# A change to a kernel

A Trainium2 kernel in raw Bass. Each change is traced through the code before it is run; then its result is given, and at the end why.

## The inputs

From the reference program:

~~~python
D_MODEL = 1024
BATCH = 1
SEQ = 1024
DEPTH = 2
DEC_BATCH = 8
DEC_SEQ = 16
PAST_LEN = 512
CHUNK = 64
META = 16
N_A_LAYERS = DEPTH // 2
N_B_LAYERS = DEPTH - N_A_LAYERS
A_HEADS = 4
A_DQK = D_MODEL // (2 * A_HEADS)
A_DV = D_MODEL // A_HEADS
A_QK = A_HEADS * A_DQK
A_V = A_HEADS * A_DV
A_IN = 2 * A_QK + 2 * A_V + 2 * A_HEADS
B_HEAD_DIM = 64
B_Q_HEADS = D_MODEL // B_HEAD_DIM
B_KV_HEADS = 4
B_GROUP = B_Q_HEADS // B_KV_HEADS
WINDOW = 128
WINDOW_CHUNKS = WINDOW // CHUNK
ROPE_THETA = 10000.0
D_FF = -(-8 * D_MODEL // (3 * 256)) * 256
EPS = 1e-6
F_BIAS_LO = 3.0
F_BIAS_HI = 6.0
kernel_name = 'yoco_mlstm_swa_sink_stream_step'
_drawn_inputs = setup_inputs
def setup_inputs(seed: int = 0) -> dict:
    key = jax.random.key(seed)
    ks = jax.random.split(key, 32)
    nrm = lambda k, shape, s: jax.random.normal(k, shape, jnp.float32) * s
    gain = lambda k, shape: 1.0 + 0.02 * jax.random.normal(k, shape, jnp.float32)
    f_bias = jnp.linspace(F_BIAS_LO, F_BIAS_HI, A_HEADS, dtype=jnp.float32)[None, :]
    a_b_gate = jnp.concatenate([nrm(ks[20], (N_A_LAYERS, A_HEADS), 0.1),
                                f_bias + nrm(ks[21], (N_A_LAYERS, A_HEADS), 0.1)], axis=-1)
    return {
        'x_prompt': nrm(ks[0], (BATCH, SEQ, D_MODEL), 1.0),
        'x_sample': nrm(ks[1], (DEC_BATCH, DEC_SEQ, D_MODEL), 1.0),
        'state_c': nrm(ks[2], (DEC_BATCH, N_A_LAYERS, A_HEADS, A_DQK, A_DV), 0.1),
        'state_n': nrm(ks[3], (DEC_BATCH, N_A_LAYERS, A_HEADS, A_DQK), 0.5),
        'state_m': nrm(ks[4], (DEC_BATCH, N_A_LAYERS, A_HEADS), 0.5),
        'cache_meta_k': nrm(ks[5], (DEC_BATCH, META, B_KV_HEADS, B_HEAD_DIM), 1.0),
        'cache_meta_v': nrm(ks[6], (DEC_BATCH, META, B_KV_HEADS, B_HEAD_DIM), 1.0),
        'cache_win_k': nrm(ks[7], (DEC_BATCH, WINDOW, B_KV_HEADS, B_HEAD_DIM), 1.0),
        'cache_win_v': nrm(ks[8], (DEC_BATCH, WINDOW, B_KV_HEADS, B_HEAD_DIM), 1.0),
        'meta_tokens': nrm(ks[9], (META, D_MODEL), 1.0),
        'norm_mix': gain(ks[10], (DEPTH, D_MODEL)),
        'norm_ffn': gain(ks[11], (DEPTH, D_MODEL)),
        'w_gate_up': nrm(ks[12], (DEPTH, D_MODEL, 2 * D_FF), D_MODEL ** -0.5),
        'w_down': nrm(ks[13], (DEPTH, D_FF, D_MODEL), D_FF ** -0.5),
        'a_w_in': nrm(ks[14], (N_A_LAYERS, D_MODEL, A_IN), D_MODEL ** -0.5),
        'a_b_gate': a_b_gate,
        'a_g_head': gain(ks[15], (N_A_LAYERS, A_V)),
        'a_w_out': nrm(ks[16], (N_A_LAYERS, A_V, D_MODEL), A_V ** -0.5),
        'g_kv': gain(ks[17], (D_MODEL,)),
        'w_kv': nrm(ks[18], (D_MODEL, 2 * B_KV_HEADS * B_HEAD_DIM), D_MODEL ** -0.5),
        'b_w_q': nrm(ks[19], (N_B_LAYERS, D_MODEL, B_Q_HEADS * B_HEAD_DIM), D_MODEL ** -0.5),
        'b_sinks': nrm(ks[22], (N_B_LAYERS, B_Q_HEADS), 0.5),
        'b_w_o': nrm(ks[23], (N_B_LAYERS, B_Q_HEADS * B_HEAD_DIM, D_MODEL), (B_Q_HEADS * B_HEAD_DIM) ** -0.5),
        'g_final': gain(ks[24], (D_MODEL,)),
    }
def setup_inputs(seed=0):
    import zlib
    import numpy as np
    out = dict(_drawn_inputs(seed))
    spreads = {}
    factors = {'norm_ffn': 3.058,
     'a_g_head': 4.907,
     'g_kv': 8.095,
     'b_sinks': 25.877,
     'g_final': 8.077,
     'cache_meta_k': 8.0,
     'cache_meta_v': 8.0}
    for name, (base, spread) in spreads.items():
        noise = np.random.default_rng([zlib.crc32(name.encode()), seed]).standard_normal(out[name].shape)
        drawn = base * np.exp(spread * noise) if base else spread * noise
        out[name] = __import__('jax').numpy.asarray(drawn.astype(out[name].dtype))
    for name, factor in factors.items():
        out[name] = (out[name] * factor).astype(out[name].dtype)
    return out
~~~

## The kernel

This version passes the check below. Parts that the changes do not touch are left out, as marked.

~~~python
from contextlib import ExitStack
import numpy as np
import concourse.bass as bass
from concourse import mybir
from concourse.alu_op_type import AluOpType as ALU
F32 = mybir.dt.float32
F32R = mybir.dt.float32r
ACT = mybir.ActivationFunctionType
AX_X = mybir.AxisListType.X
ds = bass.ds
P = 128
D = 1024
KD = D // P
META, SEQ, NB, TS = 16, 1024, 8, 16
NS = NB * TS
T = META + SEQ + NS
T_S = META + SEQ
TOK_ALL = [(0, 400), (400, 384), (784, 384)]
TOK_REAL = [(META + 384 * c, 384) for c in range(3)]
HA, DQK, DV = 4, 128, 256
# ... lines 21 to 23 left out
CHUNK, WINDOW, PAST = 64, 128, 512
EPS = 1e-6
SCORE_SCALE = HD ** -0.5
MCH = 128
# ... lines 28 to 41 left out
def _build(nc, a, ctx, upto):
# ... lines 43 to 47 left out
        return nc.alloc_sbuf_tensor_at(name, shape, dt, offset=offset), offset + (n + 31) // 32 * 32
    def sb(name, shape, dt=F32):
        t, base[0] = at(name, shape, dt, base[0])
        return t
# ... lines 52 to 79 left out
    psum = ctx.enter_context(nc.psum_tensor("psum", [P, 8, 512], F32))
# ... lines 81 to 85 left out
    S = dict(locals())
# ... lines 87 to 89 left out
class Ffn:
    def __init__(self, nc, a, s, name, layer, gain, parity, base, early, tok, before=None):
# ... lines 92 to 116 left out
        self.after = {x: self.z[x] + n for x, n in counts.items()}
# ... lines 118 to 144 left out
    def weight_hi(self, act, p):
        r = self.raw_of(p)
        act.wait_ge(self.w_loaded[r], self.z["w_loaded"][r] + 16 * (p // 2 + 1))
        act.activation(self.s["wh"][:, self.slot(p), :], self.s["raw"][:, r, :], ACT.Copy).then_inc(self.w_hi, 1)
# ... lines 149 to 165 left out
    def x_split(self, act, c):
        s = self.s
        t0, nt = self.tok[c]
        for k in range(KD):
            act.activation(s["xh"][:, k, t0:t0 + nt], s["h"][:, k, t0:t0 + nt], ACT.Copy,
                           scale=s["gains"][:, self.gain, k:k + 1]).then_inc(self.x_hi, 1)
    def squares(self, act, c):
        t0, nt = self.tok[c]
# ... lines 174 to 179 left out
    def sums(self, eng, c):
        t0, nt = self.tok[c]
        acc = self.acc[:, t0:t0 + nt]
        for k in range(1, KD):
# ... lines 184 to 187 left out
            eng.tensor_tensor(acc, acc, self.sq[:, n % 2, 0:nt], ALU.add).then_inc(self.x_sum, 1)
    def x_low(self, dve, c, k):
        s = self.s
        t0, nt = self.tok[c]
        dve.wait_ge(self.x_hi, self.z["x_hi"] + 8 * c + k + 1)
        dve.scalar_tensor_tensor(s["xl"][:, k, t0:t0 + nt], s["h"][:, k, t0:t0 + nt], s["gains"][:, self.gain, k:k + 1],
                                 s["xh"][:, k, t0:t0 + nt].bitcast(F32), ALU.mult, ALU.subtract).then_inc(self.x_lo, 1)
    def scalar(self, act, x_free, h_ready):
        s, tok = self.s, self.tok
        h, xh, gains, psum = s["h"], s["xh"], s["gains"], s["psum"]
# ... lines 198 to 263 left out
        psum, xh, xl, wh, wl, weight_tile = s["psum"], s["xh"], s["xl"], s["wh"], s["wl"], s["weight_tile"]
# ... lines 265 to 271 left out
        def gate_up(p, c, bank, entering=False):
# ... lines 273 to 360 left out
    def vector(self, dve, after=None):
        s, tok = self.s, self.tok
        h, xh, xl, gains, psum, rstd = s["h"], s["xh"], s["xl"], s["gains"], s["psum"], s["rstd"]
# ... lines 364 to 377 left out
        def product(n2, c, evac):
# ... lines 379 to 382 left out
            dve.tensor_tensor(x, x, self.gate[:, n2 % 2, t0:t0 + nt], ALU.mult).then_inc(self.hid, 1)
# ... lines 384 to 434 left out
class Mid:
# ... lines 436 to 439 left out
        self.psum, self.ident, self.gains, self.rstd = (s[x] for x in ("psum", "ident", "gains", "rstd"))
# ... lines 441 to 450 left out
        self.last = [max(g for g, x in enumerate(self.groups) if x[0] == p) for p in range(self.NP_W)]
# ... lines 452 to 463 left out
        self.st, place = at("mid_stats", [P, 2, 8, 4], F32, place)
# ... lines 465 to 479 left out
        self.rows = (row0, row1, row2)
# ... lines 481 to 492 left out
        self.after = {x: n if x == "w_loaded" else n + counts.get(x, 0) for x, n in self.z.items()}
# ... lines 494 to 529 left out
        t0 = (T_S if dec else META) + CHUNK * (d if dec else i)
# ... lines 531 to 584 left out
    def weight_scale(self, pool, p):
        pool.wait_ge(self.w_loaded[self.raw_of(p)], self.z["w_loaded"][self.raw_of(p)] + self.loads_before(p))
        v = self.raw[:, self.raw_of(p), :].rearrange("p (k n) -> p k n", k=KD)
        pool.tensor_tensor(v, v, self.gains[:, 3 if p % 6 < 2 else 4, :].unsqueeze(2).to_broadcast([P, KD, P]),
                           ALU.mult).then_inc(self.w_scaled, 1)
    def weight_hi(self, act, p):
# ... lines 591 to 604 left out
        act.activation(self.wh[:, self.wslot[p], :], self.raw[:, self.raw_of(p), :], ACT.Copy).then_inc(self.w_hi, 1)
# ... lines 606 to 611 left out
    def sync(self, sp):
# ... lines 613 to 619 left out
        with nc.allow_non_contiguous_dma("sinks"):
            for j in range(2):
                sp.dma_start(self.sink[CHUNK * j:CHUNK * j + CHUNK, 0, :], sinks[0:1, j, :].to_broadcast([CHUNK, 8]))\
                    .then_inc(self.first_ld, 16)
                for b in range(4):
                    q = 2 * TS * b + TS * j
                    sp.dma_start(self.sinkd[q:q + TS, 0, :], sinks[0:1, j, :].to_broadcast([TS, 8])).then_inc(self.first_ld, 16)
# ... lines 627 to 637 left out
        def store_rows(pair, x, items):
# ... lines 639 to 641 left out
            for j in items:
                sp.wait_ge(self.rowc, k + j + 1)
                if j == 0:
                    sp.dma_start(a[m][0].rearrange("t h d -> t (h d)")[:, cols], self.rows[0][0:META, :])\
                        .then_inc(self.row_st[0], 16)
                    if x == 1:
                        sp.wait_ge(self.x_sum, self.z["x_sum"] + 22)
                        for mp in range(2):
                            for hf in range(2):
                                q = CHUNK * mp + 32 * hf
                                sp.dma_start(self.vm[q:q + META, pair, HD * hf:HD * hf + HD],
                                             self.rows[0][0:META, HD * hf:HD * hf + HD]).then_inc(self.vml, 16)
# ... lines 654 to 656 left out
                else:
                    for b in range(NB):
                        sp.dma_start(a[d][b, WINDOW - TS:WINDOW].rearrange("t h d -> t (h d)")[:, cols],
                                     self.rows[2][TS * b:TS * b + TS, :]).then_inc(self.row_st[2], 16)
# ... lines 661 to 710 left out
    def gpsimd(self, pool):
        def sums(c):
            t0, nt = TOK_ALL[c]
            acc = self.acc[:, t0:t0 + nt]
            for k in range(1, KD):
# ... lines 716 to 719 left out
                pool.tensor_tensor(acc, acc, self.sq[:, n % 2, 0:nt], ALU.add).then_inc(self.x_sum, 1)
# ... lines 721 to 779 left out
    def scalar(self, act):
        f = self.f
        psum, flat = self.psum, self.flat
        def x_split(c):
            t0, nt = TOK_ALL[c]
            act.wait_ge(f.dn_evac, 24 * (f.passes - 1) + 8 * (c + 1))
            for k in range(KD):
                act.activation(self.xh[:, k, t0:t0 + nt], self.h[:, k, t0:t0 + nt], ACT.Copy).then_inc(self.x_hi, 1)
# ... lines 788 to 811 left out
        def step_hi(z):
# ... lines 813 to 815 left out
            act.activation(self.xh[:, 4:8, t0:t0 + CHUNK], self.ogt[:, z % 2], ACT.Copy).then_inc(self.shi, 1)
        def meta_v_rden(z):
# ... lines 818 to 826 left out
            act.activation(self.rb[:], flat[:, RD:RD + 2 * P], ACT.Copy).then_inc(self.pmc, 1)
# ... lines 828 to 841 left out
        def chunk_hi(c):
            t0, nt = TOK_REAL[c]
            act.wait_ge(self.og_ld[c], 16)
            act.activation(self.xh[:, 0:4, t0:t0 + nt], self.xl[:, 0:4, t0:t0 + nt].bitcast(F32), ACT.Copy).then_inc(self.chi, 1)
# ... lines 846 to 886 left out
    def bank(self, g):
        return g if g < 6 else g % 3
    def tensor(self, pe):
        f = self.f
        psum, flat, ident = self.psum, self.flat, self.ident
# ... lines 892 to 1009 left out
        def values(z):
# ... lines 1011 to 1023 left out
            else:
# ... lines 1025 to 1029 left out
                for mp in range(2):
                    rows = slice(CHUNK * mp, CHUNK * mp + CHUNK)
# ... lines 1032 to 1056 left out
        t0, nt = TOK_ALL[c]
# ... lines 1058 to 1069 left out
    def vector(self, dve):
        psum, flat = self.psum, self.flat
        def tables(c):
# ... lines 1073 to 1078 left out
            for x in (self.cosr, self.sinr):
                dve.tensor_tensor(x[:, t0:t0 + nt], x[:, t0:t0 + nt], r, ALU.mult).then_inc(self.rst, 1)
        def leave(g):
            dve.wait_ge(self.done, g + 1)
            if g >= self.NPROJ:
# ... lines 1084 to 1086 left out
                dve.tensor_tensor(x, x, psum[:, self.bank(g), 0:nt], ALU.add).then_inc(self.evac, 1)
# ... lines 1088 to 1095 left out
            if n % 6 == 1:
                dst = self.kv[:, 1, t0:t0 + nt] if n == 1 else self.stg[:, t0:t0 + nt]
                dve.tensor_tensor(dst, psum[:, self.bank(g), 0:nt], self.rstd[:, t0:t0 + nt], ALU.mult).then_inc(self.evac, 1)
            else:
                dve.tensor_tensor(self.stg[:, t0:t0 + nt], psum[:, self.bank(g), 0:nt], self.cosr[:, t0:t0 + nt], ALU.mult).then_inc(self.rope, 1)
        def leave_rope(g):
# ... lines 1102 to 1107 left out
            dve.tensor_tensor(self.swp[:, 0:nt], self.swp[:, 0:nt], self.sinr[:, t0:t0 + nt], ALU.mult).then_inc(self.rope, 1)
            dve.wait_ge(self.rope, 2 * k)
            x = self.stg[:, t0:t0 + nt]
            if n < 2 or n >= 6:
                dst = self.kv[:, 0, t0:t0 + nt] if n == 0 else x
                dve.tensor_tensor(dst, x, self.swp[:, 0:nt], ALU.add).then_inc(self.evac, 1)
# ... lines 1114 to 1124 left out
        def place_rows(pair, x, items):
            k = 3 * (2 * pair + x)
            for j in items:
# ... lines 1128 to 1134 left out
                dve.tensor_copy(self.rows[j][0:n, :], flat[0:n, o:o + P]).then_inc(self.rowc, 1)
# ... lines 1136 to 1169 left out
        def maxima(z):
# ... lines 1171 to 1173 left out
            pairs = lambda x: x.rearrange("p (hf mp) -> p mp hf", mp=2)
# ... lines 1175 to 1181 left out
            dve.scalar_tensor_tensor(units(st[:, u, 1, :]), units(st[:, u, 0, :]), -SCORE_SCALE,
                                     pairs(sink[:, 1, 4 * pair:4 * pair + 4]), ALU.mult, ALU.min).then_inc(self.neg, 1)
            dve.wait_ge(self.neg, z + 1)
            dve.tensor_tensor(units(st[:, u, 4, :]), pairs(sink[:, 0, 4 * pair:4 * pair + 4]), units(st[:, u, 1, :]), ALU.add)\
                .then_inc(self.dsk, 1)
        def denominators(z):
# ... lines 1188 to 1190 left out
            dve.tensor_tensor(self.st[:, u, 6, :], self.st[:, u, 3, :], self.st[:, u, 5, :], ALU.add).then_inc(self.den, 1)
# ... lines 1192 to 1198 left out
        for g in range(self.NG):
# ... lines 1200 to 1214 left out
            if g == 6:
                dve.wait_ge(self.first_ld, 16 * 12)
                dve.tensor_scalar(self.sink[:, 1, :], self.sink[:, 0, :], -1.0, None, ALU.mult).then_inc(self.rst, 1)
                dve.tensor_scalar(self.sinkd[:, 1, :], self.sinkd[:, 0, :], -1.0, None, ALU.mult).then_inc(self.rst, 1)
# ... lines 1219 to 1230 left out
def front(nc, a, s):
    at, sem, psum, ident, ones, h = s["at"], s["sem"], s["psum"], s["ident"], s["ones"], s["h"]
# ... lines 1233 to 1236 left out
    E1 = DV + 1
    place = [s["x_end"]]
    def sb(name, shape, dt=F32):
        t, place[0] = at("fr_" + name, shape, dt, place[0])
        return t
    CW = 400
    tmp = sb("tmp", [P, 4, CW])
    dgt, _ = at("fr_diag", [P, 4, P], F32, place[0])
    grow, _ = at("fr_small_rows", [6 * KD + NB * HA, P], F32, place[0] + 4 * P * 4)
    hnc = sb("hn_loaded", [P, 2, CW])
    n_in, n_out, n_rows = sb("n_in", [P, NB, HA]), sb("n_out", [P, NB * HA + HA]), sb("n_rows", [NB * HA + HA, P])
    col = sb("cols", [P, 10, 2, HA])
    ssx = sb("sums_x", [P, 10])
    small = sb("small", [P, 2, 8])
    bg = sb("gate_bias", [HA, 2])
    sm = sb("state_m", [HA, NB])
    shared = place[0]
    exb = sb("exp", [P, 2, T])
    sib = sb("state_scale", [P, 2, T])
    qkv = sb("qkv", [P, 2, 4, MCH])
    CS = sb("decode_state", [P, NB, E1])
    C = sb("state", [P, 2, E1])
    va = sb("v_ones", [P, 2, E1])
    kw = sb("k_weighted", [P, 2, MCH])
    pr = sb("weights", [P, 2, MCH])
    qs = sb("q_scaled", [P, 2, MCH])
# ... lines 1263 to 1270 stand in the diff
    place[0] = shared + 2 * T * 4
    bb, mm, t1, keep, nm = (sb(x, [HA, T]) for x in ("cumulated", "stabiliser", "t1", "keep", "neg_m"))
    rows = sb("rows", [36, T])
# ... lines 1274 to 1281 left out
    for hd in range(HA):
# ... lines 1283 to 1287 left out
    last_group = [max(g for g, (n, c) in enumerate(groups) if n == t) for t in range(NT)]
    first_group = [min(g for g, (n, c) in enumerate(groups) if n == t) for t in range(NT)]
    S0, HG = 18, 12
    O0, OUT0 = first_group[17], first_group[25]
# ... lines 1292 to 1300 stand in the diff
        return None, None
    def stores_on(t, upto):
        return sum(1 for g in range(upto + 1) if g % 4 == t and tiles[groups[g][0]][0] in ("q", "k", "v", "o")
# ... lines 1304 to 1322 left out
    ktd, vsd, numd, updd, backd = (sem("fr_pe_" + x) for x in ("k_turned", "v_scores", "num", "update", "h_turned"))
    kwd, ssq, hsd = (sem("fr_act_" + x) for x in ("k_weighted", "squares", "h_turned"))
    vad, prd, qsd, aden, den, rden, msd, facd, hnd, cup = (sem("fr_dve_" + x) for x in (
# ... lines 1326 to 1330 left out
    kwmd, csp, csu = sem("fr_act_seq_k"), sem("fr_pe_seq_update"), sem("fr_dve_seq_state")
    cs_ld, cs_st, c_st = sem("fr_states_loaded"), sem("fr_states_stored"), sem("fr_c_stored")
# ... lines 1333 to 1344 left out
    CH = list(TOK_ALL)
    XT = [("meta", 0, META)] + [("prompt", META + P * i, P) for i in range(8)] + [("sample", T_S, P)]
# ... lines 1347 to 1349 left out
    with nc.Block() as block:
        @block.sync
        def _(sp):
            def load_x(i):
                kind, t0, n = XT[i]
                src = {"meta": a["meta_tokens"], "sample": a["x_sample"].rearrange("b t d -> (b t) d")}.get(kind)
                if src is None:
# ... lines 1357 to 1371 left out
            def store_tmp(g):
# ... lines 1373 to 1379 left out
                elif kind == "o" and n - 17 < SPILL:
# ... lines 1381 to 1396 left out
            def load_rows(hd):
                u = hd % 2
                if hd >= 2:
                    sp.wait_ge(csu, NB * (hd - 1))
# ... lines 1401 to 1404 left out
                sp.dma_start(sib[:, u, :], row_d[1, hd].rearrange("(x t) -> x t", x=1).to_broadcast([P, T]))\
                    .then_inc(si_ld[u], 16)
            def load_qkv(e):
# ... lines 1408 to 1415 left out
                sp.dma_start(qkv[:, e % 2, :, 0:n], qkv_d[hd, :, :, t0:t0 + n].rearrange("j p t -> p j t"))\
                    .then_inc(qkv_ld[e % 2], 16)
            def load_states(hd):
                if hd:
                    sp.wait_ge(cs_st, 16 * hd)
                sp.dma_start(CS[:, :, 0:DV], a["state_c"][:, 0, hd].rearrange("b d e -> d b e")).then_inc(cs_ld, 16)
            def store_states(hd):
                sp.wait_ge(csu, NB * (hd + 1))
                sp.dma_start(a["c_s"][:, 0, hd].rearrange("b d e -> d b e"), CS[:, :, 0:DV]).then_inc(cs_st, 16)
            def store_c(hd):
                sp.wait_ge(cup, 9 * (hd + 1))
                sp.dma_start(a["c_p"][0, 0, hd], C[:, hd % 2, 0:DV]).then_inc(c_st, 16)
# ... lines 1428 to 1443 left out
            for w, c in (("win_k_s", "cache_win_k"), ("win_v_s", "cache_win_v")):
                sp.dma_start(a[w][:, 0:WINDOW - TS], a[c][:, TS:WINDOW]).then_inc(wcopy, 16)
            for g in range(NG + 1):
# ... lines 1447 to 1459 left out
                if g == 12:
                    sp.wait_ge(rd, 5)
                    with nc.allow_non_contiguous_dma("small"):
                        sp.dma_start(a["m_p"].rearrange("b a h -> h (a b)"), mm[:, T_S - 1:T_S]).then_inc(m_out, 16)
                        sp.dma_start(a["m_s"].rearrange("b a h -> h (a b)"), mm[:, T_S + TS - 1:T:TS]).then_inc(m_out, 16)
# ... lines 1465 to 1478 left out
                if st is not None:
# ... lines 1480 to 1491 left out
                        store_hn(10 * hd + 9)
                        store_states(hd)
                    if st == 3 and hd:
# ... lines 1495 to 1501 stand in the diff
                if g == O0 + 3 * SPILL + 3:
                    for t in range(4):
                        sp.wait_ge(tst[t], 16 * stores_on(t, O0 + 3 * SPILL - 1))
# ... lines 1505 to 1507 left out
                    sp.wait_ge(c_st, 16 * HA)
# ... lines 1509 to 1520 left out
        def _(act):
            for n, g in enumerate((a["norm_mix"][0], a["a_g_head"][0], a["norm_ffn"][0], a["g_kv"],
# ... lines 1523 to 1528 left out
            def w_split(n):
# ... lines 1530 to 1532 left out
                act.activation(wh[:, slot_of(n), :], raw[:, n % 2, :], ACT.Copy).then_inc(w_hi, 1)
            def x_squares(c):
                act.wait_ge(x_in[c], 16 * len(CHUNK_X[c]))
                for i in CHUNK_X[c]:
# ... lines 1537 to 1539 left out
                    act.activation(psum[0:n, NBK[0]:NBK[1] + 1, :].rearrange("p b c -> p (b c)"), xin[0:n, i, :], ACT.Square,
                                   accum_out=ssx[0:n, i:i + 1]).then_inc(sqd, 1)
            def x_split(c, src, gain, base):
                t0, nt = CH[c]
                for k in range(KD):
                    act.activation(xh[:, k, t0:t0 + nt], src[:, k, t0:t0 + nt], ACT.Copy,
                                   scale=1.0 if gain is None else gains[:, gain, k:k + 1]).then_inc(xhi, 1)
            def x_root(c):
                t0, nt = CH[c]
                act.wait_ge(tot, CHUNK_X[c][-1] + 1)
                act.activation(rstd[:, t0:t0 + nt], psum[:, UB, 0:nt], ACT.Sqrt, scale=1.0 / D,
                               bias=epsc[:, 0:1]).then_inc(root, 1)
            def exps(hd, lo, hi):
                u = hd % 2
                for st in range(lo, hi):
                    t0, n = STEPS[st]
                    act.activation(exb[0:n, u, t0:t0 + n], exb[0:n, u, t0:t0 + n], ACT.Exp,
                                   bias=col[0:n, st, 0, hd:hd + 1]).then_inc(exa, 1)
            def back(e):
# ... lines 1559 to 1565 left out
                act.activation(hs[:, e % 2, :, 0:n],
                               psum[:, KB, P:3 * P].rearrange("p (j t) -> p j t", j=2)[:, :, 0:n], ACT.Copy)\
                    .then_inc(hsd, 1)
            def squares(e):
# ... lines 1570 to 1574 left out
                act.activation(junk[0:n, :], psum[0:n, NBK[e % 2], 0:DV], ACT.Square, scale=small[0:n, e % 2, 2:3],
                               accum_out=small[0:n, e % 2, 3:4]).then_inc(ssq, 1)
            def weighted(e):
# ... lines 1578 to 1580 left out
                act.wait_ge(exm, 4 * hd + (1 if st == 0 else 2 if st < 5 else 3))
                if e >= 2:
                    act.wait_ge(updd, e - 1)
                last = t0 + n - 1
# ... lines 1585 to 1596 stand in the diff
            act.wait_ge(gnd, 2)
            act.wait_ge(placed, 8)
            x_split(0, h, 0, 0)
            w_split(1)
# ... lines 1601 to 1612 left out
            act.activation(t1[:], t1[:], ACT.Exp, scale=-1.0).then_inc(ra, 1)
# ... lines 1614 to 1619 left out
            act.activation(rows[32:32 + HA, :], mm[:], ACT.Exp, scale=-1.0).then_inc(ra, 1)
            w_split(5)
            for g in range(15, NG + 1):
# ... lines 1623 to 1627 left out
                if st is not None:
# ... lines 1629 to 1631 left out
                    if st >= 2:
                        back(e - 2)
                    if st <= 8:
                        weighted(e)
# ... lines 1636 to 1645 stand in the diff
                            act.wait_ge(nm_ld[(hd + 1) % 2], 16 * ((hd + 1) // 2 + 1))
                        exps(hd + 1, 2 * (st - 3), 2 * (st - 3) + 2)
                for n in range(6, NT):
                    if g == first_group[n] - 2:
                        w_split(n)
                if g >= NG - 2 and g < NG:
                    act.wait_ge(done, last_group[NT - 3 + g - (NG - 2)] + 1)
                    f.weight_hi(act, g - (NG - 2))
                if O0 <= g - 1 < OUT0:
                    i = (g - 1) % 4
# ... lines 1656 to 1662 stand in the diff
                    c = g - (OUT0 - 2)
                    act.wait_ge(done, OUT0 - 2 + c)
                    if c == 0:
                        act.wait_ge(og_ld, 16 * SPILL)
# ... lines 1667 to 1672 left out
        def _(pool):
# ... lines 1674 to 1682 left out
            def w_split(n):
                pool.wait_ge(w_hi, n + 1)
                for half in range(2):
                    v = slice(512 * half, 512 * half + 512)
                    pool.tensor_tensor(wl[:, slot_of(n), v], raw[:, n % 2, v], wh[:, slot_of(n), v].bitcast(F32),
                                       ALU.subtract).then_inc(w_lo, 1)
            def masks(hd, part):
                u = hd % 2
                if part == 0:
                    pool.wait_ge(exa, 10 * hd + 1)
                    x = exb[0:META, u, 0:META]
                    pool.affine_select(out=x, in_=x, compare_op=ALU.is_ge, fill=0.0, base=0, pattern=[[1, META]],
                                       channel_multiplier=-1).then_inc(exm, 1)
                elif part < 3:
                    pool.wait_ge(exa, 10 * hd + 1 + 4 * part)
                    t0 = META + 4 * MCH * (part - 1)
                    x = exb[:, u, t0:t0 + 4 * MCH].rearrange("p (c t) -> p c t", t=MCH)
                    pool.affine_select(out=x, in_=x, compare_op=ALU.is_ge, fill=0.0, base=0,
                                       pattern=[[0, 4], [1, MCH]], channel_multiplier=-1).then_inc(exm, 1)
                else:
                    pool.wait_ge(exa, 10 * hd + 10)
                    x = exb[:, u, T_S:T]
# ... lines 1705 to 1707 left out
                    x = exb[:, u, T_S:T].rearrange("p (b t) -> p b t", t=TS)
                    pool.affine_select(out=x, in_=x, compare_op=ALU.is_ge, fill=0.0, base=0,
                                       pattern=[[-TS, NB], [0, TS]], channel_multiplier=1).then_inc(exm, 1)
# ... lines 1711 to 1719 left out
            pool.memset(keep[:, META:T_S:MCH], 0.0).then_inc(kept, 1)
            pool.memset(keep[:, T_S:T:TS], 0.0).then_inc(kept, 1)
            pool.memset(rows[:], 0.0).then_inc(kept, 1)
            w_split(4)
            w_split(5)
            for g in range(15, NG + 1):
                hd, st = ml(g)
                if g == 17:
# ... lines 1728 to 1731 left out
                    pool.memset(qm[:], 0.0).then_inc(qmz, 1)
                    pool.memset(va[:, :, DV:E1], 1.0).then_inc(vao, 1)
                    for part in range(4):
                        masks(0, part)
                if st is not None:
# ... lines 1737 to 1760 left out
        def _(pe):
            pe.wait_ge(const, 5)
            def turn_x(c):
                pe.wait_ge(x_in[c], 16 * len(CHUNK_X[c]))
                for i in CHUNK_X[c]:
                    n = XT[i][2]
                    for half in range(2):
# ... lines 1768 to 1770 left out
                        for k in range(4):
                            x = pe.transpose(psum[:, KB + u % 2, k * P:k * P + n],
                                             xin[0:n, i, (4 * half + k) * P:(4 * half + k + 1) * P], ident[0:n, 0:n])
                        x.then_inc(turned, 1)
            def totals(c):
# ... lines 1776 to 1778 left out
                for i in CHUNK_X[c]:
                    n = XT[i][2]
                    pe.wait_ge(dgd, i + 1)
                    pe.matmul(psum[:, UB, t:t + n], ones[0:n, :], dgt[0:n, i - CHUNK_X[c][0], 0:n], start=True, stop=True)\
                        .then_inc(tot, 1)
                    t += n
            def group(g):
# ... lines 1786 to 1792 left out
                for k in range(KD):
                    if n == 0:
                        pe.wait_ge(xlo, 8 * c + k + 1)
                    elif n == 25 and k % 3 == 0:
                        pe.wait_ge(xlp, 3 * c + k // 3 + 1)
                    elif n == 25:
                        pe.wait_ge(xlo, 24 + 5 * c + k - k // 3)
                    for m, (w, x) in enumerate(((hi, xh), (hi, xl), (lo, xh))):
# ... lines 1801 to 1803 left out
            def back(e):
                st = e % 10
                n = STEPS[st][1]
                pe.wait_ge(hnd, e + 1)
                if st <= 7:
                    pe.wait_ge(kwd, e + 2)
                if e:
                    pe.wait_ge(hsd, e)
                for j in range(2):
                    x = pe.transpose(psum[:, KB, P + j * P:P + j * P + n], hn[0:n, e % 2, j * P:(j + 1) * P], ident[0:n, 0:n])
                x.then_inc(backd, 1)
            def front_part(e):
# ... lines 1816 to 1820 left out
                    pe.wait_ge(kwd, e)
                if e and st == 0:
                    pe.wait_ge(hsd, e)
# ... lines 1824 to 1829 stand in the diff
                    .then_inc(vsd, 1)
            def values(e):
                hd, st = e // 10, e % 10
                n = STEPS[st][1]
                u = e % 2
                num = psum[0:n, NBK[u], 0:E1]
                pe.wait_ge(prd, e + 1)
# ... lines 1837 to 1871 stand in the diff
            group(0)
            totals(0)
            group(1)
# ... lines 1875 to 1882 left out
            for g in range(6, NG):
                hd, st = ml(g)
                if g == 17:
                    pe.wait_ge(ra, 4)
                    pe.wait_ge(rd, 9)
                    for i, (t0, n) in enumerate(STEPS):
                        x = pe.transpose(psum[0:n, KB, i * 36:i * 36 + 36], rows[:, t0:t0 + n], ident[0:36, 0:36])
                    x.then_inc(rows_pe, 1)
                if st is not None:
                    e = 10 * hd + st
                    if st >= 2:
                        back(e - 2)
                    if st <= 9:
# ... lines 1896 to 1908 stand in the diff
        @block.vector
        def _(dve):
            def place_x(c):
                for i in CHUNK_X[c]:
                    kind, t0, n = XT[i]
                    for half in range(2):
                        u = 2 * i + half
                        dve.wait_ge(turned, u + 1)
                        dve.tensor_copy(h[:, 4 * half:4 * half + 4, t0:t0 + n],
                                        psum[:, KB + u % 2, :].rearrange("p (k t) -> p k t", k=4)[:, :, 0:n])\
                            .then_inc(placed, 1)
            def diag(c):
                for i in CHUNK_X[c]:
# ... lines 1922 to 1925 left out
                    dve.tensor_scalar(dgt[0:n, i - CHUNK_X[c][0], 0:n], ident[0:n, 0:n], ssx[0:n, i:i + 1], None, ALU.mult)\
                        .then_inc(dgd, 1)
            def x_low(c, src, gain, base):
                t0, nt = CH[c]
                for k in range(KD):
                    if gain is None and k % 3 == 0:
# ... lines 1932 to 1934 left out
                    if gain is None:
                        dve.tensor_tensor(xl[:, k, t0:t0 + nt], x, hi, ALU.subtract).then_inc(xlo, 1)
                    else:
                        dve.scalar_tensor_tensor(xl[:, k, t0:t0 + nt], x, gains[:, gain, k:k + 1], hi, ALU.mult,
# ... lines 1939 to 1944 left out
            def leave(g):
# ... lines 1946 to 1950 left out
                if kind == "gate":
                    for half, dst in enumerate((gi, gf)):
                        x = dve.tensor_tensor(dst[:, t0:t0 + nt], psum[32 * half:32 * half + HA, g % DB, 0:nt],
                                              rstd[0:HA, t0:t0 + nt], ALU.mult)
                    x.then_inc(freed, 1)
                elif kind == "out":
                    dve.tensor_tensor(h[:, j, t0:t0 + nt], h[:, j, t0:t0 + nt], o, ALU.add).then_inc(freed, 1)
                else:
# ... lines 1959 to 1962 left out
                    if kind == "q":
                        dve.scalar_tensor_tensor(tmp[:, g % 4, 0:nt], o, QSCALE, rstd[:, t0:t0 + nt], ALU.mult, ALU.mult)\
                            .then_inc(freed, 1)
                    else:
                        dve.tensor_tensor(tmp[:, g % 4, 0:nt], o, rstd[:, t0:t0 + nt], ALU.mult).then_inc(freed, 1)
            def gated(g):
# ... lines 1969 to 1974 left out
                if j >= SPILL:
                    dst = og[:, j, t0:t0 + nt]
                    if k == 3 * SPILL:
# ... lines 1978 to 1980 left out
                        dve.wait_ge(c_st, 16 * HA)
                dve.scalar_tensor_tensor(dst, tmp[:, g % 4, 0:nt], gains[:, 1, j:j + 1], hnc[:, k % 2, 0:nt],
                                         ALU.mult, ALU.mult).then_inc(ogs, 1)
            def row_step(i):
                if i == 0:
                    dve.wait_ge(smalls, 32)
                    dve.wait_ge(freed, 7)
                    dve.tensor_scalar(gf[:], gf[:], bg[:, 1:2], None, ALU.add).then_inc(aden, 1)
                    dve.tensor_scalar(gi[:], gi[:], bg[:, 0:1], None, ALU.add).then_inc(aden, 1)
                    dve.wait_ge(aden, 1)
                    dve.scalar_tensor_tensor(t1[:], gf[:], -1.0, gf[:], ALU.mult, ALU.max).then_inc(rd, 1)
                elif i == 1:
# ... lines 1993 to 1998 left out
                    dve.tensor_tensor_scan(bb[:], keep[:], gf[:], 0.0, ALU.mult, ALU.add).then_inc(rd, 1)
                elif i == 2:
                    dve.tensor_tensor_scan(mm[:, 0:T_S], gf[:, 0:T_S], gi[:, 0:T_S], 0.0, ALU.add, ALU.max).then_inc(rd, 1)
                    for b in range(NB):
                        w = slice(T_S + b * TS, T_S + (b + 1) * TS)
                        x = dve.tensor_tensor_scan(mm[:, w], gf[:, w], gi[:, w], sm[:, b:b + 1], ALU.add, ALU.max)
                    x.then_inc(rd, 1)
                elif i == 3:
# ... lines 2007 to 2011 left out
                    dve.tensor_tensor(v(t1[:, META:T_S], MCH), v(nm[:, META:T_S], MCH),
                                      mm[:, META - 1:T_S - 1:MCH].unsqueeze(2).to_broadcast([HA, NMC, MCH]), ALU.add)\
                        .then_inc(rd, 1)
                    dve.tensor_tensor(v(t1[:, T_S:T], TS), v(nm[:, T_S:T], TS),
                                      sm[:].unsqueeze(2).to_broadcast([HA, NB, TS]), ALU.add).then_inc(rd, 1)
                else:
                    dve.tensor_tensor(rows[0:HA, :], gi[:], bb[:], ALU.subtract).then_inc(rd, 1)
            def ab(e):
# ... lines 2020 to 2023 left out
                if e >= 2:
                    dve.wait_ge(updd, e - 1)
                else:
                    dve.wait_ge(vao, 1)
                dve.tensor_copy(va[0:n, u, 0:DV], psum[0:n, VB, 0:DV]).then_inc(vad, 1)
                dve.wait_ge(exm, 4 * hd + (1 if st == 0 else 2 if st < 5 else 3 if st < 9 else 4))
                dve.tensor_tensor(pr[0:n, u, 0:n], psum[0:n, VB, 2 * P:2 * P + n], exb[0:n, hd % 2, t0:t0 + n], ALU.mult)\
                    .then_inc(prd, 1)
                if st == 0:
                    dve.wait_ge(si_ld[hd % 2], 16 * (hd // 2 + 1))
                if st < 9:
                    dve.tensor_tensor(qs[:, u, 0:n], qkv[:, u, 0, 0:n], sib[:, hd % 2, t0:t0 + n], ALU.mult).then_inc(qsd, 1)
# ... lines 2036 to 2044 stand in the diff
                u = e % 2
                dve.wait_ge(ssq, e + 1)
                dve.tensor_scalar(small[0:n, u, 4:5], small[0:n, u, 3:4], 1.0 / DV, EPS, ALU.mult, ALU.add).then_inc(msd, 1)
            def normal(e):
# ... lines 2049 to 2051 left out
                dve.tensor_tensor(small[0:n, u, 6:7], small[0:n, u, 5:6], small[0:n, u, 2:3], ALU.mult).then_inc(facd, 1)
# ... lines 2053 to 2055 left out
                dve.tensor_scalar(hn[0:n, u, :], psum[0:n, NBK[u], 0:DV], small[0:n, u, 6:7], None, ALU.mult)\
                    .then_inc(hnd, 1)
            def dens(e):
# ... lines 2059 to 2061 left out
                x = psum[0:n, NBK[u], DV:E1]
                dve.wait_ge(numd, e + 1)
                dve.tensor_scalar(small[0:n, u, 1:2], x, -1.0, col[0:n, st, 1, hd:hd + 1], ALU.mult, ALU.max)\
                    .then_inc(aden, 1)
                dve.wait_ge(aden, e + 4)
                dve.tensor_tensor(small[0:n, u, 1:2], x, small[0:n, u, 1:2], ALU.max).then_inc(den, 1)
                dve.wait_ge(den, e + 1)
                dve.reciprocal(small[0:n, u, 2:3], small[0:n, u, 1:2]).then_inc(rden, 1)
            def state(e):
# ... lines 2071 to 2094 stand in the diff
            place_x(0)
            diag(0)
            dve.wait_ge(gnd, 2)
            x_low(0, h, 0, 0)
# ... lines 2099 to 2124 left out
            for g in range(13, NG + 1):
# ... lines 2126 to 2131 left out
                if g == 17:
                    dve.wait_ge(rows_pe, 1)
                    v = psum[:, KB, 0:360].rearrange("p (c x) -> p c x", x=36)
# ... lines 2135 to 2138 left out
                if st is not None:
                    e = 10 * hd + st
                    if st <= 9:
                        ab(e)
                    if 1 <= st <= 10:
                        means(e - 1)
# ... lines 2145 to 2154 stand in the diff
                        dve.tensor_copy(n_out[:, NB * HA + hd:NB * HA + hd + 1], C[:, hd % 2, DV:E1]).then_inc(nco, 1)
                if OUT0 - 2 <= g <= OUT0:
                    c = g - (OUT0 - 2)
                    x_low(c, og, None, 24 + 8 * c)
# ... lines 2159 to 2161 left out
def final(nc, a, s):
    at, sem, psum, ident, ones, h = s["at"], s["sem"], s["psum"], s["ident"], s["ones"], s["h"]
# ... lines 2164 to 2171 left out
    with nc.Block() as block:
# ... lines 2173 to 2208 left out
        def _(dve):
            dve.wait_ge(gl, 16)
            def mean_square(i):
                dve.wait_ge(sqr, 2 * i + 2)
                dve.tensor_tensor(ss[:, i, 2:3], ss[:, i, 0:1], ss[:, i, 1:2], ALU.add).then_inc(tot, 1)
                dve.wait_ge(tot, i + 1)
                dve.tensor_scalar(ss[:, i, 3:4], ss[:, i, 2:3], 1.0 / D, EPS, ALU.mult, ALU.add).then_inc(root, 1)
            mean_square(0)
            for i in range(NT):
# ... lines 2218 to 2222 left out
                for half in range(2):
                    w = slice(512 * half, 512 * half + 512)
                    dve.scalar_tensor_tensor(y[:, i % 3, w], psum[:, (2 * i + half) % 8, :], ss[:, i, 4:5], gf[:, w],
                                             ALU.mult, ALU.mult).then_inc(ev, 1)
OUTS = [("y_p", (1, SEQ, D)), ("y_s", (NB, TS, D)),
# ... lines 2228 to 2232 left out
def rotary_tables():
    pos = np.concatenate([np.arange(T_S), np.tile(META + PAST + np.arange(TS), NB)]).astype(np.float32)
# ... lines 2235 to 2256 left out
~~~

## The check

Each version is built for the chip and then run in the instruction-level simulator with its race detector on. The run must end, and the outputs must be finite and agree with the reference within bounds. A version can fail by a data race, a semaphore race, a deadlock, NaN or inf, wrong values, a read of memory that it has not written, or a refusal by the build. The simulator fills memory that was never written with NaN and refuses most reads of bytes that still belong to an earlier tile.

## Change 1, to the kernel above

~~~diff
--- before.py
+++ after.py
@@ -1263,8 +1263,8 @@
     hn = sb("hn", [P, 2, DV])
     junk = sb("junk", [P, DV])
     hs = sb("hn_turned", [P, 2, 2, MCH])
-    kwm = sb("seq_k_weighted", [P, 4, MCH])
-    qm = sb("q_masked", [P, NB, MCH])
+    kwm = sb("seq_k_weighted", [P, 2, MCH])
+    qm = sb("q_masked", [P, NB, 2 * TS])
     xin, e = at("fr_xin", [P, 10, D], F32, shared)
     place[0] = e
     gi, gf = sb("logi", [HA, T]), sb("logf", [HA, T])
@@ -1292,9 +1292,14 @@
     SPILL = 5
     DB = 3
     KB, VB, NBK, UB = 3, 4, (5, 6), 7
+    WAVES = ((0, 2, 4), (6, 1, 3), (5, 7))
+    SEQ_AT = {b: i for i, b in enumerate(b for wave in WAVES for b in wave)}
+    WAVE_BANK = (UB, NBK[0], VB)
     STEPS = [(0, META)] + [(META + MCH * c, MCH) for c in range(NMC)] + [(T_S, NS)]
     def slot_of(n):
         return n % 3
+    def seq_rows(b):
+        return slice(2 * TS * (b // 2), 2 * TS * (b // 2) + 2 * TS)
     def ml(g):
         if S0 <= g < S0 + HG * HA:
             return (g - S0) // HG, (g - S0) % HG
@@ -1495,7 +1500,7 @@
                         load_states(hd)
                 if O0 <= g < OUT0:
                     load_hn(g)
-                if g == S0 + HG * HA + 1:
+                if g == S0 + HG * HA + 2:
                     sp.wait_ge(nrd, 1)
                     sp.dma_start(a["n_s"].rearrange("b a h d -> (b a h) d"), n_rows[0:NB * HA, :]).then_inc(n_st, 16)
                     sp.dma_start(a["n_p"].rearrange("b a h d -> (b a h) d"), n_rows[NB * HA:NB * HA + HA, :]).then_inc(n_st, 16)
@@ -1585,12 +1590,10 @@
                 act.activation(kw[0:n, e % 2, :], psum[0:n, KB, 0:P], ACT.Copy, scale=exb[0:n, hd % 2, last:last + 1])\
                     .then_inc(kwd, 1)
             def seq_weighted(hd, b):
-                i = NB * hd + b
-                if i >= 4:
-                    act.wait_ge(csp, i - 3)
+                rows = seq_rows(b)
                 last = T_S + TS * b + TS - 1
-                x = act.activation(kwm[:, i % 4, :], psum[:, KB, 0:P], ACT.Copy, scale=exb[:, hd % 2, last:last + 1])
-                x.then_inc(kwmd, 1)
+                act.activation(kwm[rows, b % 2, :], psum[rows, KB, 0:P], ACT.Copy, scale=exb[rows, hd % 2, last:last + 1])\
+                    .then_inc(kwmd, 1)
             w_split(0)
             x_squares(0)
             act.wait_ge(const, 5)
@@ -1636,10 +1639,12 @@
                     if st == 9:
                         act.wait_ge(ktd, e + 1)
                         act.wait_ge(exm, 4 * hd + 4)
-                        for b in range(NB):
+                        if hd:
+                            act.wait_ge(csp, NB * hd)
+                        for b in SEQ_AT:
                             seq_weighted(hd, b)
                     if st == 10:
-                        act.wait_ge(csp, NB * (hd + 1))
+                        act.wait_ge(kwmd, NB * (hd + 1))
                         act.sem_inc(kwd, 1)
                     if hd + 1 < HA and 3 <= st <= 7:
                         if st == 3:
@@ -1656,7 +1661,7 @@
                     nt = CH[groups[g - 1][1]][1]
                     act.wait_ge(freed, g)
                     act.activation(tmp[:, i, 0:nt], tmp[:, i, 0:nt], ACT.Sigmoid).then_inc(sig, 1)
-                if g == S0 + HG * HA:
+                if g == S0 + HG * HA + 1:
                     act.wait_ge(ntd, 1)
                     act.activation(n_rows[:], psum[0:NB * HA + HA, KB, 0:P], ACT.Copy).then_inc(nrd, 1)
                 if OUT0 - 2 <= g <= OUT0:
@@ -1824,6 +1829,8 @@
                 pe.transpose(psum[0:n, KB, 0:P], qkv[:, u, 1, 0:n], ident[:]).then_inc(ktd, 1)
                 if e:
                     pe.wait_ge(prd, e)
+                if e and st == 0:
+                    pe.wait_ge(csu, e // 10 * NB - 2)
                 for j in range(2):
                     pe.transpose(psum[0:n, VB, j * P:(j + 1) * P], qkv[:, u, 2 + j, 0:n], ident[:])
                 pe.matmul(psum[0:n, VB, 2 * P:2 * P + n], qkv[:, u, 1, 0:n], qkv[:, u, 0, 0:n], start=True, stop=True)\
@@ -1837,35 +1844,34 @@
                 pe.wait_ge(qsd, e + 1)
                 if e >= 2:
                     pe.wait_ge(hnd, e - 1)
+                if hd and st == 0:
+                    pe.wait_ge(csu, NB * hd)
+                    pe.sem_inc(updd, 1)
                 if 1 <= st <= 8:
                     pe.wait_ge(cup, 9 * hd + st)
                     pe.matmul(num, qs[:, u, 0:n], C[:, hd % 2, :], start=True, stop=False)
                 elif st == 9:
                     pe.wait_ge(cs_ld, 16 * (hd + 1))
                     pe.wait_ge(ncd, hd + 1)
-                    for b in range(NB):
-                        pe.matmul(num, qm[:, b, :], CS[:, b, :], start=(b == 0), stop=False)
+                    for par in range(2):
+                        for b in range(par, NB, 2):
+                            pe.matmul(psum[seq_rows(b), NBK[u], 0:E1], qm[:, b, :], CS[:, b, :], start=(par == 0), stop=False)
                 pe.matmul(num, pr[0:n, u, 0:n], va[0:n, u, :], start=(st == 0), stop=True).then_inc(numd, 1)
                 if st < 9:
                     pe.wait_ge(kwd, e + 1)
-                    if hd and st == 0:
-                        pe.wait_ge(csu, NB * hd)
-                    elif st:
+                    if st:
                         pe.wait_ge(cup, 9 * hd + st)
                     pe.matmul(psum[:, UB, 0:E1], kw[0:n, u, :], va[0:n, u, :], start=True, stop=True).then_inc(updd, 1)
+            def seq_updates(hd, wave):
+                if wave == 0:
+                    pe.wait_ge(cup, 9 * hd + 9)
+                    pe.wait_ge(hnd, 10 * hd + 9)
                 else:
-                    pe.wait_ge(cup, 9 * hd + 9)
-                    pe.wait_ge(hnd, e)
-                    for b in range(NB):
-                        i = NB * hd + b
-                        pe.wait_ge(kwmd, i + 1)
-                        if b >= 2:
-                            pe.wait_ge(csu, i - 1)
-                        x = pe.matmul(psum[:, UB if b % 2 == 0 else NBK[1 - u], 0:E1], kwm[:, i % 4, :], va[:, u, :],
-                                      start=True, stop=True)
-                        x.then_inc(csp, 1)
-                    pe.wait_ge(csu, NB * (hd + 1))
-                    pe.sem_inc(updd, 1)
+                    pe.wait_ge(csu, NB * hd + 3 * wave)
+                for b, bank in zip(WAVES[wave], WAVE_BANK):
+                    rows = seq_rows(b)
+                    pe.wait_ge(kwmd, NB * hd + SEQ_AT[b] + 1)
+                    pe.matmul(psum[:, bank, 0:E1], kwm[rows, b % 2, :], va[rows, 1, :], start=True, stop=True).then_inc(csp, 1)
             pe.wait_ge(gl, 112)
             pe.transpose(psum[:, UB, 0:6 * KD + NB * HA], grow[:], ident[0:6 * KD + NB * HA, 0:6 * KD + NB * HA]).then_inc(grt, 1)
             turn_x(0)
@@ -1896,13 +1902,15 @@
                         if e == 0:
                             pe.wait_ge(cols_ev, 1)
                         front_part(e)
-                if g == S0 + HG * HA:
+                if g == S0 + HG * HA + 1:
                     pe.wait_ge(nco, HA)
                     pe.wait_ge(hsd, 10 * HA)
                     pe.transpose(psum[0:NB * HA + HA, KB, 0:P], n_out[:], ident[:]).then_inc(ntd, 1)
                 group(g)
                 if st is not None and st <= 9:
                     values(10 * hd + st)
+                if st is not None and st >= 9:
+                    seq_updates(hd, st - 9)
             f.tensor(pe, lambda pe, q: pe.wait_ge(freed, min(NG - 2 + q, NG)))
             m.tensor(pe)
             f1.tensor(pe, m.bank_free)
@@ -2036,9 +2044,9 @@
                 else:
                     dve.wait_ge(qmz, 1)
                     x = qm[:]
-                    diag_blocks = bass.AP(x.tensor, x.offset, [list(x.ap[0]), [MCH + TS, NB], [1, TS]])
-                    dve.tensor_tensor(diag_blocks, qkv[:, u, 0, :].rearrange("p (b t) -> p b t", t=TS),
-                                      sib[:, hd % 2, t0:t0 + n].rearrange("p (b t) -> p b t", t=TS), ALU.mult)\
+                    diag_blocks = bass.AP(x.tensor, x.offset, [list(x.ap[0]), [4 * TS, NB // 2], [3 * TS, 2], [1, TS]])
+                    pairs = lambda y: y.rearrange("p (j b t) -> p j b t", b=2, t=TS)
+                    dve.tensor_tensor(diag_blocks, pairs(qkv[:, u, 0, :]), pairs(sib[:, hd % 2, t0:t0 + n]), ALU.mult)\
                         .then_inc(qsd, 1)
             def means(e):
                 n = STEPS[e % 10][1]
@@ -2071,24 +2079,21 @@
                 hd, st = e // 10, e % 10
                 t0, n = STEPS[st]
                 v = hd % 2
-                if st < 9:
-                    dve.wait_ge(updd, e + 1)
-                    if st == 0:
-                        if hd >= 2:
-                            dve.wait_ge(c_st, 16 * (hd - 1))
-                        dve.tensor_copy(C[:, v, :], psum[:, UB, 0:E1]).then_inc(cup, 1)
-                    else:
-                        last = t0 + n - 1
-                        dve.scalar_tensor_tensor(C[:, v, :], C[:, v, :], sib[:, v, last:last + 1], psum[:, UB, 0:E1],
-                                                 ALU.mult, ALU.add).then_inc(cup, 1)
+                dve.wait_ge(updd, e + 1)
+                if st == 0:
+                    if hd >= 2:
+                        dve.wait_ge(c_st, 16 * (hd - 1))
+                    dve.tensor_copy(C[:, v, :], psum[:, UB, 0:E1]).then_inc(cup, 1)
                 else:
-                    for b in range(NB):
-                        i = NB * hd + b
-                        dve.wait_ge(csp, i + 1)
-                        last = T_S + TS * b + TS - 1
-                        dve.scalar_tensor_tensor(CS[:, b, :], CS[:, b, :], sib[:, v, last:last + 1],
-                                                 psum[:, UB if b % 2 == 0 else NBK[1 - e % 2], 0:E1], ALU.mult, ALU.add)\
-                            .then_inc(csu, 1)
+                    last = t0 + n - 1
+                    dve.scalar_tensor_tensor(C[:, v, :], C[:, v, :], sib[:, v, last:last + 1], psum[:, UB, 0:E1],
+                                             ALU.mult, ALU.add).then_inc(cup, 1)
+            def seq_states(hd, wave):
+                for b, bank in zip(WAVES[wave], WAVE_BANK):
+                    dve.wait_ge(csp, NB * hd + SEQ_AT[b] + 1)
+                    last = T_S + TS * b + TS - 1
+                    dve.scalar_tensor_tensor(CS[:, b, :], CS[:, b, :], sib[:, hd % 2, last:last + 1], psum[:, bank, 0:E1],
+                                             ALU.mult, ALU.add).then_inc(csu, 1)
             dve.wait_ge(grt, 1)
             dve.tensor_copy(gains[:].rearrange("p n k -> p (n k)"), psum[:, UB, 0:6 * KD]).then_inc(gnd, 1)
             dve.tensor_copy(n_in[:].rearrange("p b h -> p (b h)"), psum[:, UB, 6 * KD:6 * KD + NB * HA]).then_inc(gnd, 1)
@@ -2145,10 +2150,13 @@
                         normal(e - 1)
                     if st <= 9:
                         dens(e)
+                    if st < 9:
                         state(e)
+                    else:
+                        seq_states(hd, st - 9)
                     if st == 8:
                         dve.tensor_copy(CS[:, :, DV], n_in[:, :, hd]).then_inc(ncd, 1)
-                    if st == 10:
+                    if st == 11:
                         dve.wait_ge(csu, NB * (hd + 1))
                         dve.wait_ge(cup, 9 * (hd + 1))
                         dve.tensor_copy(n_out[:, hd:NB * HA:HA], CS[:, :, DV])
~~~

### Trace

1. The diff in order.
- `kwm` shrinks to [P,2,128] and `qm` to [P,8,32].
- `WAVES`, `SEQ_AT`, `WAVE_BANK` = (7,5,4) and `seq_rows` are new.
- The `n_s`/`n_p` store moves to g = 68, and the turn of `n_out` and the ACT copy to g = 67.
- `seq_weighted` works on 32 rows. ACT waits `csp` once per head, and its bump of `kwd` now waits on `kwmd`.
- `front_part` gains a wait on `csu`.
- `values` moves the bump of `updd` to the next head's st 0, and splits the `qm` products by quadrant.
- `seq_updates` and `seq_states` run at st 9, 10 and 11.
- The `qm` write pattern changes, and the `n_out` copy moves to st 11.

2. Does the `qm` pattern hit the right columns? Slot b starts at 32b, and its block should start 16(b%2) further. The pattern gives 64j + 48·par. For b=0 that is 0. For b=1 it is 48 = 32+16. For b=7 it is 192+48 = 240 = 224+16, ending at 256, the row's end. The inputs, split (j,b,t), have the same order and counts 4,2,16. The rest of `qm` is zero from `pool.memset(qm[:], 0.0)`, and `qmz` is waited on. The values and the bounds are right.

3. Written bits of `num` at st 9 (bank 6). With par=0, b=0,2,4,6 write quadrants 0 to 3 with `start=True`; each clears only its own quadrant. With par=1, b=1,3,5,7 accumulate there, their foreign 16 rows adding zero. The full `pr` product then has `start=(st==0)`, false, and adds on all four. Output starts are 0/32/64/96, M=32, which the Trainium skill's TensorE page allows as column tiles. These use all 128 rows of K, so no different row tiles meet in the bank.

4. `kwm`: is anything stale or wrong in the 32-row product? For b=3 the rows are 32:64, slot 1, and the scale is column T_S+63 of `exb`. The block mask and the causal mask leave only rows 48..63 of that column nonzero, so sequence 2's rows give zero. The eight (rows, slot) pairs are distinct: b and b+1 share rows but differ in slot. The next head overwrites them after `act.wait_ge(csp, NB * hd)`, which is 8 for hd=1, all products done. Both operands start at the same partition, 32(b//2).

5. Waves at hd=0. `SEQ_AT` = 0:0, 2:1, 4:2, 6:3, 1:4, 3:5, 5:6, 7:7. ACT produces in that order, so `kwmd` +1 matches. Wave 0 puts row groups 0,1,2 into banks 7,5,4. Wave 1 waits `csu` 3 and puts groups 3,0,1 there. Wave 2 waits `csu` 6 and puts groups 2,3 into banks 7,5. Within a wave each row tile has its own bank, and between waves a DVE read stands. DVE waits `csp` 1..3, 4..6, 7..8, read from the same banks through the same `zip`.

6. Are the three banks free at wave 0? Bank 7: `cup` 9 says state(8) has read. Bank 5: `hnd` 9 says normal(8) has read, and the ACT square precedes it through `ssq`. Bank 4: `values(9)` waited `prd` 10, whose DVE copy of values came earlier in order. All three are covered.

7. Next head, e=10. `front_part` writes bank 4 after `csu` ≥ 8·1−2 = 6; the last reader of bank 4 is b=3, the sixth. `values(10)` waits `csu` 8 before bank 5, then bank 7. In hd=3 the same wait is 22, with wave 1's third read at 16+6.

8. Counts of `updd`. States 0..8 give 9. `ab(10)` waits 9, `va` slot 0, last used by e=8. At `values(10)` the bump gives 10 and the product 11. `ab(11)` waits 10 before writing `va` slot 1, which the waves read; the bump comes only after `csu` 8. `state(10)` waits 11. The bump follows the completed ninth (through `cup`) and precedes the next product, so no mix of increments meets a wait. After head 3 the count is 39; no printed line wants 40, though later lines are left out.

9. Can it hang? PE wave 0 needs `hnd` 9, from `normal(8)`, which DVE runs at st 9 before `seq_states`. Wave 1 at PE st 10 needs `csu` 3, from DVE st 9. DVE at st 10 waits `csp` 6, from PE st 10, whose group needs only earlier `freed` from DVE. ACT at st 10 waits `kwmd` 8, its own work. ACT at head 1 st 9 waits `csp` 8, long past. Sync's `store_states` waits `csu` 8, now reached at st 11; the g on which it stands and the loads behind it are partly left out, but tiles are loaded ahead. No cycle appears in the printed lines.

10. Bank 3 (`KB`). Previously the removed loop made PE wait for all eight `kwmd` before st 10. Now wave 0 waits for three. At PE st 10, `back(8)` transposes into `KB` columns P:3P. Its waits are `hnd` 9, `hsd` 8, and `kwd` only `if st <= 7`. ACT's `hsd` 8 comes from its `back(7)`, before the `seq_weighted` calls. So ACT's reads 4..8 of `KB` columns 0:P have no wait before this PE write. Is it a data race? The columns are disjoint, 0:128 against 128:384, so no byte is shared. It is a bank conflict only if the two overlap in time, which the PSUM page makes a hardware error.

11. How close in time? ACT starts its eight small copies once `ktd` 10 arrives, in `front_part(9)`. After that PE runs `group(g)`, 24 products of 384 or 400 columns, then the nine products of `values(9)` (which also waits on DVE), then wave 0 with `hnd` 9. Eight 128-column copies at about 0.3 µs, by the ScalarE page, take about 2.4 µs. The group alone takes longer, so the reads normally end first. A bank check that goes by order alone could still flag this pair; a check by bytes or by actual overlap would not.

12. The rest of `KB`: `front_part(10)` waits `kwd` 10, bumped after `kwmd` 8, and `hsd` 10. At g=67 PE waits `nco` 4 (DVE g=65) and `hsd` 40. ACT reads after `ntd`, sync at g=68 after `nrd`. `n_out` copies `CS` after `csu` 8 and `cup` 9.

13. `CS`: the products of `values(9)` read it, and `seq_states` writes it after `csp`. The TensorE page has MATMULs complete in program order, so `csp` implies those reads ended. The SBUF regions only shrink.

14. Weighing. Values, counts, banks and quadrants agree. The riskiest new access is PE's `back(8)` in `KB` beside ACT's reads 4..8. Only disjoint columns and the long `group(g)` before it keep them apart, with no closing wait. Of the other new accesses, waves 1 and 2 close at `pe.wait_ge(csu, NB * hd + 3 * wave)` and the next head's writes to bank 4 at the `csu` −2 wait. The forecast is a pass, with a bank conflict on `KB` as the main alternative.

Verdict before the run: it passes the check (chance of passing: 66 in 100).

### Result

The version failed with a data race.

~~~text
PsumBankConflict: PSUM bank conflict (core 0): PE WRITE(psum) and the earlier Activation READ(psum) both use PSUM bank 3, partitions 0-31, and nothing orders them: the earlier instruction is Activation instruction #111 and engine PE is only synchronized with Activation instructions through #109.
Prior Instruction I-1450 : ACT Activation out=[dt.float32@fr_seq_k_weighted_85_set+128:[[256, 32], [1, 128]]] in=[dt.float32@psum_set+1536:[[4096, 32], [1, 128]], 0, dt.float32@fr_exp_73_set+1071:[[2336, 32], [1, 1]], 0] func=ActivationFunctionType.Copy  update:S[fr_act_seq_k]++1
Current Instruction I-6178 :  PE Matmult wait:S[fr_act_h_turned]>=8 out=[dt.float32@psum_set+1664:[[4096, 128], [1, 128]]] in=[dt.float32@ident_51_set:[[128, 128], [1, 128]], dt.float32@fr_hn_82_set:[[512, 128], [1, 128]]] start_tensor_calc=True stop_tensor_calc=True is_transpose=True tile_size=(128, 128) tile_position=(0, 0) 
~~~

## Trying a fix

Step 10 found it: Activation #111 is `seq_weighted(0, 1)`, fifth read (column 1071 = 1040+31, slot offset 128); wave 0's third `kwmd` wait reaches #109; PE's `>=8` on `hsd` is `back(8)`. Disjoint columns do not excuse bank 3. `back(8)` must wait for all eight reads.

~~~diff
--- before.py
+++ after.py
@@ -1813,4 +1813,6 @@
                 if st <= 7:
                     pe.wait_ge(kwd, e + 2)
+                else:
+                    pe.wait_ge(kwmd, NB * (e // 10 + 1))
                 if e:
                     pe.wait_ge(hsd, e)
~~~

For e = 8 the wait is 8, for e = 38 it is 32, so every ACT read of bank 3 precedes the turn. ACT issues all eight at st 9 without needing `back(8)`, so no cycle arises; the next head's increments wait for `csp`, which follows this wait. The later `back(9)` repeats the count harmlessly. The remaining risk is a second fault in the waves or in the left-out sync lines around `store_states`. Chance of passing: 85 in 100.

The patched version passed the check.

The run confirms that the wait on `kwmd` closes the bank 3 conflict and that no second fault shows in the check; the patched version was not run on a chip. It cures the fault. It puts the turn in `back(8)`, and the PE work queued behind it, after ACT's last copies. At `back(9)` the same count is already met, so the `else` there adds nothing. No further place needs mending in the printed lines. That ACT reaches its eight copies without needing `back(8)` rests in part on lines 1559 to 1565 and 1629 to 1631, which are left out; the run, which ended, bears it out.

## Why change 1 failed

The rule is the Trainium skill's PSUM page's: two engines may not touch one bank and quadrant at once, even at disjoint columns; the check, by its message, reports such a pair when nothing orders the two. Before change 1, the loop in `values(9)` waited for all eight `kwmd` ahead of `back(8)` in PE order. A real overlap is a hardware error, with wrong data likely for a colliding read; how often a chip would meet it was not run.

The trace in hindsight. Step 10 named the pair and showed that no wait stands between them, but then called it a conflict only if the two overlap in time. Step 11 set the missing order aside with "the reads normally end first", an estimate of durations, and supposed that a bank check might go by bytes or actual overlap. Step 14 then ranked the pair as an alternative to a pass.

The estimate was also loose. It started ACT's copies at `ktd` 10, while the printed code also has `act.wait_ge(exm, 4 * hd + 4)`, and `back(7)` stands ahead of them in ACT's order. Duration is no order in any case.

The counts of `SEQ_AT`, the `qm` offsets, `updd` at 39, and `csu` 6 and 22 hold on recount, and the patched version passes with them unchanged. Step 9's remark that tiles are loaded ahead leans on left-out lines of the sync block.

To carry over. When a change moves, splits or removes a loop of semaphore waits, list every later access by that engine to the same PSUM bank that leaned on them, and require that a wait, direct or through a chain of waits, orders it against each other engine's access in a shared quadrant; neither disjoint columns nor estimated durations replace that order.
